# A change to a kernel

A Trainium2 kernel in Tile. Each change is traced through the code before it is run; then its result is given, and at the end why.

## The inputs

From the reference program:

~~~python
D_MODEL = 1024
BATCH = 1
SEQ = 256
DEPTH = 1
GRID_W = 64
CTX_LEN = 256
EPS = 1e-6
POS_BASE = 10000.0
N_MOD = 6
GLA_HEADS = 4
GLA_DK = 64
GLA_DV = 128
GLA_RANK = 16
GLA_GATE_NORM = 16.0
GLA_CHUNK = 64
GLA_QK_W = GLA_HEADS * GLA_DK
GLA_V_W = GLA_HEADS * GLA_DV
HY_WIDTH = D_MODEL - GLA_V_W
HY_ORDER = 2
HY_BANDS = 16
HY_EMB = 2 * HY_BANDS + 1
HY_HIDDEN = 64
HY_SHORT = 3
HY_MIN_DECAY = math.log(1e-2) / 1.5
HY_MAX_DECAY = math.log(1e-2) / 0.3
HY_FILTER_SCALE = 0.02
PROJ_SPLITS = (GLA_QK_W, 2 * GLA_QK_W, 2 * GLA_QK_W + GLA_V_W, 2 * GLA_QK_W + 2 * GLA_V_W,
               2 * GLA_QK_W + 2 * GLA_V_W + GLA_RANK, 2 * GLA_QK_W + 2 * GLA_V_W + 2 * GLA_RANK)
D_IN = 2 * GLA_QK_W + 2 * GLA_V_W + 2 * GLA_RANK + (HY_ORDER + 1) * HY_WIDTH
N_EXPERTS = 16
EC_FACTOR = 2
D_EXPERT = 1024
DEPTH_2 = 2
HEAD_DIM = 64
MLA_HEADS = 8
MLA_Q_RANK = 256
MLA_KV_RANK = 128
MLA_NOPE = 64
MLA_ROPE = 32
MLA_V = 64
DSA_HEADS = 4
IDX_HEADS = 8
IDX_DIM = 32
DIL_HEADS = 4
def setup_inputs(seed=0):
    out = dict(first_inputs(seed))
    for name, value in second_inputs(seed + 1).items():
        if name != "x":
            out[name + "_2"] = value
    return out
def setup_inputs(seed=0):
    import zlib
    import numpy as np
    out = dict(_drawn_inputs(seed))
    spreads = {}
    factors = {'c_ctx': 3.165,
     'norm_mix_g': 3.926,
     'gla_ba_f': 4.954,
     'gla_ba_b': 5.014,
     'gla_norm_g': 6.502,
     'hy_conv_b': 3.17,
     'hy_freq': 5.948,
     'norm_ffn_g': 4.985,
     'mla_q_norm_2': 8.0,
     'mla_kv_norm_2': 6.723,
     'router_group_b_2': 8.0,
     'router_expert_b_2': 8.0}
    for name, (base, spread) in spreads.items():
        noise = np.random.default_rng([zlib.crc32(name.encode()), seed]).standard_normal(out[name].shape)
        drawn = base * np.exp(spread * noise) if base else spread * noise
        out[name] = jnp.asarray(drawn.astype(out[name].dtype))
    for name, factor in factors.items():
        out[name] = (out[name] * factor).astype(out[name].dtype)
    return out
~~~

## The kernel

This version passes the check below. Parts that the changes do not touch are left out, as marked.

~~~python
import math
from contextlib import ExitStack, contextmanager, nullcontext
from collections import deque
from itertools import chain, cycle
import numpy as np
import concourse.bass as bass
import concourse.bacc as bacc
import concourse.tile as tile
from concourse import mybir
from concourse.bass_utils import run_bass_kernel_spmd
from concourse.masks import make_identity
F32 = mybir.dt.float32
BF = mybir.dt.bfloat16
# ... lines 14 to 20 left out
D = 1024
NRING = 3
NR = 9
NX = 4
RB1 = 9
RB2 = 7
ORDERED = {getattr(mybir.EngineType, e) for e in ("PE", "DVE", "Activation", "Pool")}
# ... lines 28 to 37 stand in the diff
ALPHA = (2.0 * 2) ** 0.25
TWO_PI = 2.0 * math.pi
C1 = 6.28125
C2 = float(np.float32(TWO_PI - C1))
DIL = (1, 4, 16)
ROOMS = (("HTh HTl", 2048), ("m2", 1024), ("lae", 512), ("modc dcy", 32), ("sc", 16), ("sel", 4),
# ... lines 44 to 59 left out
VEC2_OFF = {n: 16 * i for i, (n, _) in enumerate(VEC2_ROWS)}
def run(*gens, ratio=1):
    gens = list(gens)
    while gens:
        for i, g in enumerate(list(gens)):
            for _ in range(1 if i == 0 and len(gens) > 1 else ratio):
# ... lines 66 to 70 left out
def mix(a, b, n):
    i = 0
    for _ in a:
# ... lines 74 to 77 left out
def shape_constants():
# ... lines 79 to 115 left out
    mats = [Lf, Lf - Lf[:, reff], Lb, Lb - Lb[:, refb],
            (same & (s > tt)) * g, (same & (s < tt)) * g,
            (s > tt) * g, (s < tt) * g, np.full((128, 128), g),
            (s <= tt) * 1.0, np.ones((128, 128))]
# ... lines 120 to 129 left out
    c["masks"] = np.stack(ms, 0).reshape(4, 2, 128, 256).transpose(2, 0, 1, 3).reshape(128, 2048).astype(mybir.dt.np(BF))
# ... lines 131 to 133 left out
    sel = np.zeros((128, 2, 2), f)
    for nb in range(2):
        for base in (0, 64):
            for i in range(2):
                sel[base + 32 * nb + i, nb, i] = 1.0
    c["sel"] = sel.reshape(128, 4)
# ... lines 140 to 146 left out
class K:
    def __init__(self, ctx, tc, A, dbg=None):
# ... lines 149 to 153 left out
        for i in range(NR):
# ... lines 155 to 161 left out
    def room(self, i, shape, dt=F32, name="room"):
        if i == XT2:
            return self.b2.tile(shape, dt, name=name, tag="xT2")
        return (self.ring if i < NR else self.ring2 if i < NR + NX else self.ringb).tile(shape, dt, name=name, tag=f"w{i}")
# ... lines 166 to 176 left out
    def ps(self, name="ps", b=None, hold=False):
        while b is None or b in self.held:
# ... lines 179 to 183 left out
    def free(self, pt):
        self.held = {b: t for b, t in self.held.items() if t is not pt}
    def slot(self):
        self.rc = (self.rc + 1) % NRING
        return self.room(self.rc, [128, 2048], name="w")
# ... lines 189 to 200 left out
    def fetch(self, *where):
        for t in where:
            if isinstance(t, int):
                self.turn.append(t)
            self.where.append(t)
            self.fetch_one()
    def fetch_one(self):
# ... lines 208 to 210 left out
        while not self.where:
            t = self.turn.pop(0)
# ... lines 213 to 219 left out
    def next_w(self):
        if not self.ahead:
            self.fetch_one()
        return self.ahead.popleft()
    def split(self, hi, lo, src, scale=None, eng=None):
        nc = self.nc
        if scale is None:
            nc.scalar.activation(hi, src, AF.Copy)
            (eng or nc.vector).tensor_tensor(lo, src, hi.bitcast(F32), ALU.subtract)
        else:
            nc.scalar.activation(hi, src, AF.Copy, scale=scale)
            nc.vector.scalar_tensor_tensor(lo, src, scale, hi.bitcast(F32), op0=ALU.mult, op1=ALU.subtract)
# ... lines 232 to 242 left out
    def w_rows(self, *rows, room=None):
        t = self.slot() if room is None else room
# ... lines 245 to 250 left out
    def copy(self, out, in_, scale=None):
        self.flip ^= 1
        if self.flip:
            if scale is None:
# ... lines 255 to 257 left out
        else:
            self.nc.scalar.activation(out, in_, AF.Copy, scale=1.0 if scale is None else scale)
    def mm(self, out, lhsT, rhs, start=True, stop=True):
        self.nc.tensor.matmul(out, lhsT, rhs, start=start, stop=stop)
# ... lines 262 to 264 left out
    def rsq(self, v, scale, eps, name):
        y = self.small(list(v.shape), name + "y", dt=I32)
        for _ in self.rsq_steps(y, v, scale, eps, name):
            pass
        return y.bitcast(F32)
    def rsq_steps(self, y, v, scale, eps, name):
# ... lines 271 to 280 left out
        yield
        nc.vector.tensor_scalar(y, b, -1, 0x5f3759df - 2 ** 31, op0=ALU.mult, op1=ALU.add)
        yield
        y = y.bitcast(F32)
# ... lines 285 to 296 stand in the diff
                                              ap=[[0, 128], [1, n]]))
    def consts(self):
        nc, cp = self.nc, self.cp
        self.z6 = self.room(6, [128, 1664], name="mats")
        self.warm = self.m1.tile([128, 512], BF, name="warm")
        nc.vector.memset(self.warm, 0.0)
        pt = self.m1.tile([1, 1], F32, name="sin0")
        nc.scalar.activation(pt, self.warm[0:1, 0:1], AF.Sin)
# ... lines 305 to 310 left out
    def keep_warm(self, n, b=None):
        if not n:
            return
        pt = self.ps("warm", b)
        for _ in range(n):
            self.mm(pt, self.warm[:, 0:128], self.warm)
# ... lines 317 to 322 left out
    def consts_late(self):
        nc, A, cp = self.nc, self.A, self.cp
        self.identb = cp.tile([128, 128], BF, name="identb")
# ... lines 326 to 340 left out
    def mods_load(self):
# ... lines 342 to 347 left out
        self.sel = p.tile([128, 4], F32, name="sel")
        nc.gpsimd.dma_start(self.sel, A["k_sel"])
# ... lines 350 to 357 left out
    def mods(self, m, cols, room):
# ... lines 359 to 361 left out
        for kp in range(4):
            src = self.A["w_ada"][0, kp * 256:(kp + 1) * 256, m * D:(m + 1) * D].rearrange("(k p) c -> p k c", p=128)
            if room[kp] is None:
# ... lines 365 to 378 left out
        for nb in range(2):
# ... lines 380 to 384 left out
        for k in range(8):
            self.mm(pt[:, 2 * k:2 * k + 2], row[:, (k % 4) * 128:(k % 4 + 1) * 128],
                    self.sel[:, 2 * (k // 4):2 * (k // 4) + 2])
        nc.vector.tensor_copy(cols, pt[:, :16].rearrange("p (k i) -> p k i", i=2))
        yield
    def mods_x(self, mods, tags, ahead=()):
        nc, p, A = self.nc, self.m1, self.A
        accs, ahead = {}, deque(ahead)
        def load(m, kp):
            src = A["w_ada"][0, kp * 256:(kp + 1) * 256, m * D:(m + 1) * D].rearrange("(k p) c -> p k c", p=128)
            if not tags:
                w = self.w(src, [128, 2, D])
                if ahead:
                    self.fetch(*ahead.popleft())
# ... lines 399 to 402 left out
        def add(m, kp, out, wt):
            if kp == 0:
                accs[m] = p.tile([128, D], F32, name="modacc", tag=("idft", "modacc")[m % 2])
            acc = accs[m]
            for kk in range(2):
                c = self.siluc[:, 2 * kp + kk:2 * kp + kk + 1]
                if kp == kk == 0:
                    nc.vector.tensor_scalar(acc, wt[:, kk, :], c, None, op0=ALU.mult)
                else:
                    nc.vector.scalar_tensor_tensor(acc, wt[:, kk, :], c, acc, op0=ALU.mult, op1=ALU.add)
        def end(m, out):
            acc = accs[m]
            if out.shape[1] == 8:
                pt = self.ps("modt")
                for k in range(8):
                    self.mm(pt[:, k:k + 1], acc[:, k * 128:(k + 1) * 128], self.ones[:, 0:1])
                nc.vector.tensor_add(out.rearrange("p (n j) -> p n j", n=2), pt[:, :8].rearrange("p (n j) -> p n j", n=2),
                                     self.badaT[:, 2 * m:2 * m + 2])
            else:
                for nb in range(2):
                    r = 2 * m + nb
                    pt = self.ps("modb")
                    cs = slice(nb * 512, (nb + 1) * 512)
                    nc.vector.scalar_tensor_tensor(acc[0:12, cs], self.bada, self.ident[0:12, r:r + 1], acc[0:12, cs],
                                                   op0=ALU.mult, op1=ALU.add)
                    self.mm(pt, self.ones, acc[:, cs])
# ... lines 429 to 532 left out
    def mixer1(self):
# ... lines 534 to 537 left out
                m1.tile([128, n], F32, name="room", tag=tag)
# ... lines 539 to 542 left out
        room = [m1.tile([128, 2, D], F32, name="wmod", tag=t) for t in ("HTh", "Q8", "HTl")]
        room.append(self.room(4, [128, 2, D], name="wmod"))
        room = [[r[:, j] for j in range(2)] for r in room]
        room0 = [self.hip.tile([128, D], F32, name="wmod", tag="wl", bufs=3) for _ in range(3)]
        room0 += [m1.tile([128, D], F32, name="wmod", tag=t) for t in ("m2", "idft")]
        with self.tc.manual_schedule(engines={mybir.EngineType.PE}):
# ... lines 549 to 571 left out
            def stats():
                nc.gpsimd.tensor_add(x[:, 0], x[:, 0], pos[0])
                for nb in range(2):
                    cs = slice(nb * 512, (nb + 1) * 512)
# ... lines 576 to 645 left out
        def cols(pts):
# ... lines 647 to 653 left out
            def low(k0, wl):
                for k in range(2):
                    for c, i, pt in pts:
                        self.mm(pt, wl[:, k, c * 128:(c + 1) * 128], hTh[i][:, k0 + k], start=False,
                                stop=(k0 + k == 7))
                yield
            return high, low
        def toks(acc, tiles):
# ... lines 662 to 668 left out
            def low(k0, wl):
                for k in range(2):
                    for i in tiles:
                        ts = slice(i % 2 * 128, (i % 2 + 1) * 128)
                        self.mm(acc[i], hTh[i // 2][:, k0 + k, ts], wl[:, k], start=False, stop=(k0 + k == 7))
                yield
# ... lines 675 to 893 left out
        def gla_out(sct):
# ... lines 895 to 906 left out
            def outs(t):
                po = [self.ps("o") for _ in range(2)]
# ... lines 909 to 929 left out
            def transposed(t):
# ... lines 931 to 933 left out
                ts = slice(t * 128, (t + 1) * 128)
# ... lines 935 to 951 left out
        mats = self.z6[:, 0:1152].rearrange("p (m c) -> p m c", m=9)
        nc.sync.dma_start(mats, A["k_mats"][:, 0:1152].rearrange("p (m c) -> p m c", m=9))
        both = self.cp.tile([128, 2, 128], F32, name="tri")
# ... lines 955 to 960 stand in the diff
        nc.sync.dma_start(gm, A["k_glamask"].rearrange("p (a b) -> p a b", a=2))
        nc.sync.dma_start(wr, A["w_router"].rearrange("p (k e) -> p k e", k=8))
        wa = m1.tile([33, 512], F32, name="wa", tag="lae")
# ... lines 964 to 984 left out
        self.fetch(7, 3, 8)
# ... lines 986 to 1000 left out
        def w_out_hy():
            for k in (4, 5, 6, 7):
                wh, wl = self.halves(wo[k // 2][:, k % 2])
                for part in range(2):
                    for t in range(2):
                        ts = slice(t * 128, (t + 1) * 128)
                        for nb in range(2):
                            if k == 4 and part == 0:
                                po[t, nb] = self.ps("wo", 2 + 2 * t + nb)
                            cs = slice(nb * 512, (nb + 1) * 512)
                            if part == 0:
                                self.mm(po[t, nb], yTh[:, k, ts], wh[:, cs], start=(k == 4), stop=False)
                                self.mm(po[t, nb], yTl[:, k, ts], wh[:, cs], start=False, stop=False)
                            else:
                                self.mm(po[t, nb], yTh[:, k, ts], wl[:, cs], start=False, stop=False)
                        yield
        def w_out_gla():
# ... lines 1018 to 1023 left out
            def end(t, nb, ss):
                ts, cs, pt = slice(t * 128, (t + 1) * 128), slice(nb * 512, (nb + 1) * 512), po[t, nb]
                for k in range(4):
                    self.mm3(pt, (yTh[:, k, ts], yTl[:, k, ts]), [a[:, cs] for a in w[k]], start=False, stop=(k == 3))
                tm = m1.tile([128, 512], F32, name="wot", tag=("lae", "aT")[nb])
                nc.vector.tensor_mul(tm, pt, m2[:, cs])
                nc.vector.tensor_add(x[:, t, cs], x[:, t, cs], tm)
                nc.scalar.activation(tm, x[:, t, cs], AF.Square, accum_out=ss)
# ... lines 1032 to 1040 left out
        for k in range(8):
            self.mm(pt[:, 0:16], self.ones, wrb[:, k, 0:16], start=(k == 0), stop=(k == 7))
# ... lines 1043 to 1100 left out
    def moe1(self, order):
# ... lines 1102 to 1105 left out
            q.tile([128, 2048], F32, name="room", tag=tag)
        xh = self.b2.tile([128, 2, D], F32R, name="xh1", tag="y2")
        xl = self.b2.tile([128, 2, D], F32R, name="xl1", tag="xT2")
# ... lines 1109 to 1116 left out
        for t in range(2):
            tm = xr[:, t]
            r = self.rs[t].bitcast(F32)
            nc.scalar.activation(xh[:, t], x[:, t], AF.Copy, scale=r)
            nc.scalar.activation(tm, x[:, t], AF.Copy, scale=r)
            nc.gpsimd.tensor_tensor(xl[:, t], tm, xh[:, t].bitcast(F32), ALU.subtract)
# ... lines 1123 to 1130 left out
            nc.vector.match_replace(wk, m8, src, -1.0)
            src = wk
        self.keep_warm(W3)
# ... lines 1134 to 1145 stand in the diff
        xsTs, Gs, Ss = {}, {}, {}
        def gather(gg):
            S = q.tile([128, 2, 8, 32], F32R, name="S1", tag="y1")
            for t in range(2):
                nc.vector.tensor_tensor(S[:, t], self.iota[:, None, 32:64].to_broadcast([128, 8, 32]),
                                        key[:, t, 8 * gg:8 * gg + 8, None].to_broadcast([128, 8, 32]), ALU.is_equal)
            xsT = q.tile([128, 8, 256], F32, name="xsT1", tag="xsT1")
            Ss[gg] = S.rearrange("p t e c -> p t (e c)").bitcast(F32)
            for i in range(2):
                xsTs[2 * gg + i] = xsT[:, :, i * 128:(i + 1) * 128]
            Sv = S.rearrange("p t e c -> p t (e c)")
            for b in range(4):
                pt = self.ps("ga")
                for j in range(2):
                    k = 2 * b + j
                    for i, (src, t) in enumerate(((xh, 0), (xl, 0), (xh, 1), (xl, 1))):
                        self.mm(pt[:, j * 256:(j + 1) * 256], src[:, t, k * 128:(k + 1) * 128], Sv[:, t],
                                start=(i == 0), stop=(i == 3))
                for j in range(2):
                    k = 2 * b + j
                    if j:
                        nc.vector.tensor_scalar(xsT[:, k, :], pt[:, j * 256:(j + 1) * 256], self.scf[:, k:k + 1],
                                                self.mcf[:, 0, k:k + 1], op0=ALU.mult, op1=ALU.add)
                    else:
                        nc.scalar.activation(xsT[:, k, :], pt[:, j * 256:(j + 1) * 256], AF.Identity,
                                             scale=self.scf[:, k:k + 1], bias=self.mcf[:, 0, k:k + 1])
                yield
# ... lines 1173 to 1189 left out
        extra = [q.tile([128, 2048], F32, name="wx", tag=t) for t in ("dilf", "hh1")]
        self.ssx = self.sm.tile([128, 2, 2], F32, name="ssx")
        self.fetch(*range(NR, NR + 5), (self.rc + 1) % NRING, NR + 5, (self.rc + 2) % NRING, self.rc, *range(NR + 6, NR + RB1), *extra)
        first = gather(0)
        for _ in range(2):
            next(first)
        order.__exit__(None, None, None)
        for g in range(4):
# ... lines 1198 to 1200 left out
            pg = [self.ps("pg") for _ in range(2)]
            pu = [self.ps("pu") for _ in range(2)]
            for kp in range(4):
                for pp in (pg, pu):
                    wt = [self.next_w() for _ in range(4)]
                    for kk in range(2):
                        k = 2 * kp + kk
                        for nb in range(2):
                            for e in range(4):
                                self.mm(pp[nb][32 * e:32 * e + 32, :], xsT[:, k, e * 32:(e + 1) * 32],
# ... lines 1211 to 1226 left out
            if g == 1:
                run(gather(1))
                onehot(1)
            py = [self.ps("py") for _ in range(2)]
            for kp in range(4):
                wt = [self.next_w() for _ in range(4)]
# ... lines 1233 to 1239 left out
            for nb in range(2):
                cs = slice(nb * 512, (nb + 1) * 512)
                nc.vector.scalar_tensor_tensor(y[:, cs], py[nb], Gs[g][1], m5[:, cs], op0=ALU.mult, op1=ALU.mult)
# ... lines 1243 to 1254 left out
        room = self.z6[:, 1408:1608]
# ... lines 1256 to 1316 left out
    def mixer2(self, l, xtok, gain, bias, factors, rs, tok, o, p):
# ... lines 1318 to 1359 left out
        def proj(c0, c1):
            for c in range(c0, c1, 512):
                n = min(512, c1 - c)
                pts = [self.ps("pj2", hold=True) for _ in range(2)]
                def low(wl, k0, m, n, pts, c):
                    for t in range(2):
                        for k in range(m):
                            self.mm(pts[t][:, :n], xTh[:, k0 + k, t * 128:(t + 1) * 128], wl[:, k, :], start=False,
                                    stop=(k0 + k == 7))
                        if k0 + m == 8:
                            put(pts, c, n, t)
                    yield
# ... lines 1372 to 1477 left out
        def dsa_index():
# ... lines 1479 to 1494 left out
            for t in (1, 0):
# ... lines 1496 to 1498 left out
                acc = accs[t]
# ... lines 1500 to 1509 left out
        def dsa_top():
            for t in (1, 0):
                n = nk[t]
                acc = accs[t]
# ... lines 1514 to 1641 left out
        def w_o_first():
            for k in range(6):
# ... lines 1644 to 1646 left out
                for part in range(2):
                    for t in range(2):
                        ts = slice(t * 128, (t + 1) * 128)
                        for nb in range(2):
                            cs = slice(nb * 512, (nb + 1) * 512)
                            if part == 0:
                                self.mm(pts[t, nb], oTh[:, k, ts], wh[:, cs], start=(k == 0), stop=False)
                                self.mm(pts[t, nb], oTl[:, k, ts], wh[:, cs], start=False, stop=False)
                                yield
                            else:
                                self.mm(pts[t, nb], oTh[:, k, ts], wl[:, cs], start=False, stop=False)
# ... lines 1658 to 1677 left out
        self.fetch(8, 7)
# ... lines 1679 to 1697 left out
    def transposed(self, src, dst, scale, bias, parts):
        nc = self.nc
        def evac(pt, b, ts, eng):
            for j in range(4):
                k = 4 * b + j
                pv, sc = pt[:, j * 128:(j + 1) * 128], scale[:, k:k + 1]
                bi = None if bias is None else bias[:, k:k + 1]
                if eng == nc.vector:
                    eng.tensor_scalar(dst[:, k, ts], pv, sc, bi, op0=ALU.mult, **({} if bias is None else dict(op1=ALU.add)))
                else:
                    eng.activation(parts[0][:, k, ts], pv, AF.Copy if bias is None else AF.Identity, scale=sc,
                                   **({} if bias is None else dict(bias=bi)))
        tss = [slice(t * 128, (t + 1) * 128) for t in range(2)]
        for b in range(2):
            pts = [self.ps("xT") for _ in range(2)]
# ... lines 1713 to 1718 left out
            ks = slice(4 * b, 4 * b + 4)
            for t, eng in ((1, nc.gpsimd), (0, nc.vector)):
                eng.tensor_tensor(parts[1][:, ks, tss[t]], dst[:, ks, tss[t]], parts[0][:, ks, tss[t]].bitcast(F32),
                                  ALU.subtract)
    def route2_logits(self, l, s, y, sT, lg, o_trans, end):
# ... lines 1724 to 1739 left out
        def steps(g, n):
            for _ in range(n):
# ... lines 1742 to 1779 left out
        for t, (r, mean, _) in enumerate(norms):
            nc.vector.scalar_tensor_tensor(lg[:, t], self.rc1[:, l], mean, pls[t][:, 0:40], op0=ALU.mult, op1=ALU.add)
            nc.vector.scalar_tensor_tensor(lg[:, t], lg[:, t], r, self.rb[:, l], op0=ALU.mult, op1=ALU.add)
        return norms
    def route2(self, s, q, y, xh, xl, lg, norms):
        nc = self.nc
# ... lines 1786 to 1795 stand in the diff
            nc.vector.max(m8[:, t], lg[:, t, 0:8])
        for t in range(2):
            nc.vector.max_index(i8[:, t], m8[:, t], lg[:, t, 0:8])
        cold = q.tile([128, 2, 4], F32, name="cold")
        nc.vector.tensor_tensor(cold, self.iota[:, None, 0:4].to_broadcast([128, 2, 4]),
                                i8[:, :, 0:1].to_broadcast([128, 2, 4]), ALU.not_equal)
        nc.vector.scalar_tensor_tensor(le.rearrange("p t (g e) -> p t g e", g=4),
# ... lines 1803 to 1806 left out
        for t in range(2):
            nc.vector.max(m2[:, t], le[:, t])
        for t in range(2):
            nc.vector.max_index(i2[:, t], m2[:, t], le[:, t])
        oh = q.tile([128, 2, 2, 32], F32, name="oh")
# ... lines 1812 to 1824 stand in the diff
        count, room_ = le[:, 0], le[:, 1]
        nc.vector.tensor_copy(count, pp[:, 64:96])
# ... lines 1827 to 1833 stand in the diff
                js = slice(i, i + n // 2)
                tm = q.tile([128, n // 2, n], F32, name="picked")
                nc.vector.tensor_tensor(tm, perm[:, js], src[:, None, :].to_broadcast([128, n // 2, n]), ALU.mult)
                nc.vector.tensor_reduce(out[:, js], tm, axis=AX.X, op=ALU.add)
        def order():
            sc = q.tile([128, 32], F32, name="score")
            nc.vector.scalar_tensor_tensor(sc, count, 32.0, self.iota[:, 0:32], op0=ALU.mult, op1=ALU.subtract)
            for i in range(0, n, n // 2):
                js = slice(i, i + n // 2)
                tm = q.tile([128, n // 2, n], F32, name="picked")
                nc.vector.tensor_tensor(tm, sc[:, None, NS:].to_broadcast([128, n // 2, n]),
                                        sc[:, NS:][:, js, None].to_broadcast([128, n // 2, n]), ALU.is_gt)
                nc.vector.tensor_reduce(rank[:, js], tm, axis=AX.X, op=ALU.add)
            nc.vector.tensor_tensor(perm, self.iota[:, 0:n, None].to_broadcast([128, n, n]),
                                    rank[:, None, :].to_broadcast([128, n, n]), ALU.is_equal)
            idf = q.tile([128, 32], F32, name="score")[:, 0:n]
            pick(idf, self.iota[:, NS:32])
            nc.vector.tensor_copy(ids, idf)
            for t in range(2):
                pick(keyd[:, t], key[:, t, NS:])
        def gates():
            e4 = q.tile([128, 2, 4], F32, name="e4")
            nc.vector.tensor_tensor(e4, lg[:, :, 0:4], m8[:, :, 0:1].to_broadcast([128, 2, 4]), ALU.subtract)
# ... lines 1857 to 1861 left out
            nc.vector.tensor_tensor(w[:, 0], m2[:, :, 1], m2[:, :, 0], ALU.subtract)
# ... lines 1863 to 1867 left out
            for j in range(2):
                nc.vector.tensor_tensor(oh[:, :, j], oh[:, :, j], w[:, 2 + j, :, None].to_broadcast([128, 2, 32]), ALU.mult)
            nc.vector.tensor_add(gate, oh[:, :, 0], oh[:, :, 1])
            for t in range(2):
                pick(gated[:, t], gate[:, t, NS:])
            nc.vector.memset(room_[:, 0:NS], float(BIG))
            nc.vector.tensor_scalar(room_[:, NS:], rank, NB - 0.5, float(BIG - SMALL), op0=ALU.is_lt, op1=ALU.mult)
            nc.vector.tensor_scalar(room_[:, NS:], room_[:, NS:], float(SMALL), None, op0=ALU.add)
            cm = q.tile([128, 1 + ROUNDS], F32, name="cm")
            over = q.tile([128, 32], F32, name="score")
            nc.vector.tensor_tensor(over, count, room_, ALU.subtract)
            nc.vector.tensor_reduce(cm[:, 0:1], over, axis=AX.X, op=ALU.max)
            for j in range(ROUNDS):
                nc.vector.tensor_scalar(cm[:, 1 + j:2 + j], cm[:, 0:1], j * BIG + 0.5, None, op0=ALU.is_gt)
            nc.vector.tensor_reduce(cm[:, 0:1], cm[:, 1:], axis=AX.X, op=ALU.add)
            nc.vector.tensor_copy(nr, cm[:, 0:1])
# ... lines 1884 to 1889 stand in the diff
        return r
    def loads2(self, l, groups, ids=None):
        nc, A = self.nc, self.A
        named = {}
        def expert(i):
            if i < NS or ids is None:
                return i
            if i not in named:
                c = i - NS
                _, vs = nc.values_load_multi_w_load_instructions(
                    ids()[0:1, c:c + 4], [mybir.EngineType.SP], min_val=NS, max_val=31,
                    skip_runtime_bounds_check_because="they are a permutation of NS to 31, worked out from ranks that differ")
# ... lines 1902 to 1913 left out
            return d_[l, bass.ds(e, 1)].rearrange("o p (k c) -> p (o k) c", k=2)
        def gu(g):
            return [(lambda i=i, h=h: gu_src(i, h), [128, 4, 512]) for h in range(2) for i in groups[g][1]]
# ... lines 1917 to 1923 stand in the diff
        keys = (lambda t, i, m: r.all_keys[:, t, i:i + m]) if further else r.keys
        gate = (lambda t, i: r.all_gates[:, t, i:i + 1]) if further else r.gate
        xsTs, Ss, Gs = {}, {}, {}
        last = len(groups) - 1
        def gather(g0, then=None):
            gs = range(g0, min(g0 + 3, last + 1))
            m = 128 * len(gs)
            S = self.cp.tile([128, 2, 384], F32R, name="S2", tag="gb")
            xsT = q.tile([128, 8, 384], F32, name="xsT2", tag="xsT2")
            for t in range(2):
                g = g0
                while g in gs:
                    n, places = groups[g]
                    e = g
                    while e in gs and groups[e][0] == n and (further or (groups[e][1][0] < NS) == (places[0] < NS)):
                        e += 1
                    k = (e - g) * 128 // n
                    Sv = S[:, t, (g - g0) * 128:(e - g0) * 128].rearrange("p (e c) -> p e c", c=n)
                    nc.vector.tensor_tensor(Sv, self.iota[:, None, 32:32 + n].to_broadcast([128, k, n]),
                                            keys(t, places[0], k)[:, :, None].to_broadcast([128, k, n]), ALU.is_equal)
                    g = e
            for g in gs:
                c = slice((g - g0) * 128, (g - g0 + 1) * 128)
                Ss[g], xsTs[g] = S[:, :, c], xsT[:, :, c]
            if then:
                then()
            for k in range(8):
                pt = self.ps("ga2")[:, :m]
                for i, (src, t) in enumerate(((xh, 0), (xl, 0), (xh, 1), (xl, 1))):
                    self.mm(pt, src[:, t, k * 128:(k + 1) * 128], S[:, t, :m], start=(i == 0), stop=(i == 3))
                if k % 2:
                    nc.vector.tensor_scalar(xsT[:, k, :m], pt, g_col[:, k:k + 1], b_col[:, k:k + 1],
                                            op0=ALU.mult, op1=ALU.add)
                else:
                    nc.scalar.activation(xsT[:, k, :m], pt, AF.Identity, scale=g_col[:, k:k + 1],
                                         bias=b_col[:, k:k + 1])
        def onehot(g):
            n, places = groups[g]
            S = Ss.pop(g).bitcast(F32)
# ... lines 1963 to 1969 left out
            for j, i in enumerate(places):
                c = slice(n * j, n * j + n)
                for t in range(2):
# ... lines 1973 to 1982 stand in the diff
                for k in range(4 * h, 4 * h + 4):
                    for j, w in enumerate(wt):
                        c = slice(n * j, n * j + n)
                        self.mm(pg[c, :], xsT[:, k, c], w[:, k % 4, :], start=(k == 0), stop=(k == 7))
            hid = hids[g] = q.tile([128, 256], F32, name="hid2", tag="hid2", bufs=2)
            nc.scalar.activation(hid, pg[:, 0:256], AF.Silu)
            nc.vector.tensor_mul(hid, hid, pg[:, 256:512])
        def hid_transposed(g):
            hid = hids.pop(g)
# ... lines 1992 to 1994 left out
            hidT = q.tile([128, 2, 128], F32, name="hidT2", tag="hidT2")
            nc.vector.tensor_copy(hidT, pt[:, 0:256].rearrange("p (f s) -> p f s", f=2))
            return hidT
# ... lines 1998 to 2004 stand in the diff
                py = self.ps("py2")
                for f in range(2):
                    for j, w in enumerate(wd):
                        c = slice(n * j, n * j + n)
                        self.mm(py[c, :], hidT[:, f, c], w[:, f, nb * 512:(nb + 1) * 512], start=(f == 0), stop=(f == 1))
                c = slice(nb * 512, (nb + 1) * 512)
                nc.scalar.activation(yh[:, c], py, AF.Copy, scale=gs)
                nc.vector.scalar_tensor_tensor(yl[:, c], py, gs, yh[:, c].bitcast(F32), op0=ALU.mult, op1=ALU.subtract)
            ys[g] = (yh, yl)
        def scatter(g):
            G = Gs.pop(g)[0]
            yh, yl = ys.pop(g)
            for t in range(2):
                for nb in range(2):
                    pt = self.ps("sct2")
                    c = slice(nb * 512, (nb + 1) * 512)
                    Gv = G[:, t * 128:(t + 1) * 128]
                    self.mm(pt, Gv, yh[:, c], start=True, stop=False)
                    self.mm(pt, Gv, yl[:, c], start=False, stop=True)
# ... lines 2024 to 2041 stand in the diff
            next(residual)
        for g in range(last + 1):
            if g < last:
# ... lines 2045 to 2050 left out
            if g % 3 == 1 and g + 2 <= last:
                gather(g + 2)
# ... lines 2053 to 2069 left out
    def room2(self):
        if self.b2 is None:
            self.b2 = self.ctx.enter_context(self.tc.tile_pool(name="b2", bufs=1, reuse_waits="tile"))
            self.b2.tile([128, 2, D], F32, name="room", tag="y2")
            self.ring2 = self.ctx.enter_context(self.tc.tile_pool(name="ring2", bufs=1, reuse_waits="tile"))
            for i in range(NR, NR + NX):
                self.room(i, [128, 2048])
        return nullcontext()
    def block2(self, out):
# ... lines 2079 to 2087 left out
        for l in range(2):
# ... lines 2089 to 2112 left out
                norms = self.route2_logits(l, x, y, sT, lg, *ends)
                self.banks(range(8))
            with self.more_ring(RB2), tc.tile_pool(name=f"me{l}", bufs=1, reuse_waits="tile") as q:
                extra = [q.tile([128, 2048], F32, name="wx", tag="yhl2", bufs=2) for _ in range(2)]
# ... lines 2117 to 2123 stand in the diff
                    for nb in range(2):
                        cs = slice(nb * 512, (nb + 1) * 512)
                        r = q.tile([128, 2, 512], F32, name="gb2")
                        for i in range(2):
# ... lines 2128 to 2130 left out
                        for t in range(2):
                            ys = y[:, t, cs]
                            nc.vector.scalar_tensor_tensor(ys, ys, ALPHA, r[:, 0], op0=ALU.mult, op1=ALU.mult)
                            nc.vector.scalar_tensor_tensor(ys, r[:, 1], ALPHA, ys, op0=ALU.mult, op1=ALU.add)
                    yield
                res = residual()
                next(res)
                r = self.routes = self.route2(x, q, y, xh, xl, lg, norms)
                self.moe2_round(l, q, GROUPS, r, xh, xl, y, vc("ln1_g_2"), vc("ln1_b_2"), res, extra, order)
# ... lines 2140 to 2143 left out
                with tc.If(rv > 0):
                    key = r.all_keys
                    nc.vector.tensor_tensor(key, key, r.room[:, None, :].to_broadcast([128, 2, 32]), ALU.subtract)
                    nc.vector.tensor_scalar(key, key, float(BIG), None, op0=ALU.add)
                    with tc.For_i(0, rv, 1):
                        nc.vector.tensor_scalar(key, key, -float(BIG), None, op0=ALU.add)
                        self.moe2_round(l, q, FURTHER, r, xh, xl, y, vc("ln1_g_2"), vc("ln1_b_2"))
# ... lines 2151 to 2155 left out
            if l == 0:
                for cs in (slice(0, 512), slice(512, D)):
                    nc.scalar.activation(x[:, 0, cs], y[:, 0, cs], AF.Identity, scale=st[0][1], bias=nm)
                    nc.vector.tensor_scalar(x[:, 1, cs], y[:, 1, cs], st[1][0], st[1][1], op0=ALU.subtract, op1=ALU.mult)
# ... lines 2160 to 2163 left out
        nc.vector.scalar_tensor_tensor(x[:, 1], y[:, 1], st[1][0], gb[:, 0], op0=ALU.subtract, op1=ALU.mult)
        nc.vector.scalar_tensor_tensor(x[:, 1], x[:, 1], st[1][1], gb[:, 1], op0=ALU.mult, op1=ALU.add)
        nc.sync.dma_start(outv[:, 1], x[:, 1])
        for nb in range(2):
            cs = slice(nb * 512, (nb + 1) * 512)
            nc.vector.tensor_mul(x[:, 0, cs], x[:, 0, cs], gb[:, 0, cs])
            (nc.vector if nb else nc.gpsimd).tensor_add(x[:, 0, cs], x[:, 0, cs], gb[:, 1, cs])
            nc.sync.dma_start(outv[:, 0, cs], x[:, 0, cs])
# ... lines 2172 to 2181 left out
def layout(inputs):
# ... lines 2183 to 2185 left out
    def blocks(w, cuts):
        w = np.asarray(w).reshape(8, 128, -1).transpose(1, 0, 2)
        return np.concatenate([w[:, :, a:b].reshape(128, -1) for a, b in zip(cuts, cuts[1:])], axis=1)
    allin["w_in"] = blocks(inputs["w_in"][0], (0, 512, 1024, 1536, 1568, 2080, 2592, 3104))
    allin["w_in_2"] = np.stack([blocks(w, (0, 512, 1024, 1096, 1608, 2120, 2632, 3144, 3400)) for w in inputs["w_in_2"]])
    gu = [np.asarray(inputs[n]).reshape(2, 32, 2, 4, 128, 256) for n in ("expert_w_gate_2", "expert_w_up_2")]
    allin["expert_w_gate_up_2"] = np.stack(gu, axis=5).transpose(0, 1, 2, 4, 3, 5, 6).reshape(2, 32, 2, 128, 2048)
# ... lines 2193 to 2199 left out
    allin["vecs_2"] = np.concatenate([np.asarray(inputs[n]).reshape(16, 128) for n, _ in VEC2_ROWS])
# ... lines 2201 to 2230 left out
~~~

## The check

Each version is built for the chip and then run in the instruction-level simulator with its race detector on. The run must end, and the outputs must be finite and agree with the reference within bounds. A version can fail by a data race, a semaphore race, a deadlock, NaN or inf, wrong values, a read of memory that it has not written, or a refusal by the build. The simulator fills memory that was never written with NaN and refuses most reads of bytes that still belong to an earlier tile. Tile gives a tile its slot at its first write; tiles of one tag take their slots in the order in which the code first writes them, while other ready work may be reordered; a deadlock over slots is found when the kernel is built. The race detector takes semaphore waits and drains, with what follows from them, as order. Queue order serves between TensorE's matmuls and transposes, except in the row-tile case below; on another engine it does not order a compute instruction's write after an earlier compute instruction's read, whatever the distance. It also counts as data races, when nothing orders them, two engines on one PSUM bank and 32-partition quadrant, reads included; two matmuls from different row tiles of one tiling mode into one bank and quadrant; and two Pool instructions in which different Q7 cores both read or both write the same 16 partitions, the cores being counted from each operand's start partition. A wait on an engine's compute instruction covers its earlier compute instructions. Most reads of SBUF or PSUM bytes last written under another tensor's name are refused, padding included.

## Change 1, to the kernel above

~~~diff
--- before.py
+++ after.py
@@ -28,10 +28,10 @@
 XT2 = -1
 W1, W3, W4, W5, W6, V1, V2, V3 = 9, 16, 12, 4, 5, 2, 3, 2
 AHEAD = {7: (10,), 10: (3,), 11: (4, 9), 12: (11, 12), 13: (5, 6)}
-NS, NB, BIG, SMALL = 8, 4, 64, 32
+NS, NB, BIG, SMALL = 6, 6, 64, 32
 PAIRS = [(BIG, (i, i + 1)) for i in range(0, NS + NB, 2)]
 QUADS = [(SMALL, tuple(range(i, i + 4))) for i in range(NS + NB, 32, 4)]
-GROUPS = PAIRS[:4] + [QUADS[0], PAIRS[4], QUADS[1], PAIRS[5]] + QUADS[2:]
+GROUPS = PAIRS[:3] + [g for two in zip(QUADS, PAIRS[3:]) for g in two] + QUADS[3:]
 FURTHER = [(BIG, (i, i + 1)) for i in range(0, 32, 2)]
 A1, A2, A3 = 24, 8, 6
 ROUNDS = -(-(256 - SMALL) // BIG)
@@ -285,12 +285,14 @@
         z = self.small(sh, name + "z")
         for c2 in (1.0, 4.0, 256.0):
             if sh[-1] == 1:
-                nc.vector.scalar_tensor_tensor(z, y, t, y, op0=ALU.mult, op1=ALU.mult)
+                nc.vector.tensor_scalar(z, y, t, y, op0=ALU.mult, op1=ALU.mult)
+                yield
+                nc.vector.tensor_scalar(y, z, -3.0 * c2, y, op0=ALU.add, op1=ALU.mult)
             else:
                 nc.vector.tensor_mul(z, y, y)
                 nc.vector.tensor_mul(z, z, t)
-            yield
-            nc.vector.scalar_tensor_tensor(y, z, -3.0 * c2, y, op0=ALU.add, op1=ALU.mult)
+                yield
+                nc.vector.scalar_tensor_tensor(y, z, -3.0 * c2, y, op0=ALU.add, op1=ALU.mult)
             yield
     def bcast_row(self, dst, row_dram, n, eng=None):
         (eng or self.nc.gpsimd).dma_start(dst, bass.AP(tensor=row_dram.tensor, offset=row_dram.offset,
@@ -955,6 +957,7 @@
         nc.sync.dma_start(both, A["k_mats"][:, 1152:1408].rearrange("p (m c) -> p m c", m=2))
         self.tri, self.ones = both[:, 0], both[:, 1]
         self.warm = both.rearrange("p a b -> p (a b)").bitcast(BF)
+        self.trib, self.onesb = self.warm[:, 1:256:2], self.warm[:, 257:512:2]
         self.iota = self.cp.tile([128, 96], F32, name="iota")
         nc.sync.dma_start(self.iota, A["k_iota"])
         gm = m1.tile([128, 2, 128], U32, name="glam")
@@ -1134,12 +1137,12 @@
         pt = self.ps("sel")
         for t in range(2):
             self.tr(pt[:, t * 16:(t + 1) * 16], wk[:, t * 128:(t + 1) * 128])
-        sel = q.tile([128, 2, 16], F32, name="sel1")
+        sel = q.tile([128, 2, 16], BF, name="sel1")
         nc.vector.tensor_scalar(sel, pt[:, 0:32].rearrange("p (t e) -> p t e", t=2), 0.0, None, op0=ALU.is_lt)
         pp = self.ps("pos")
-        self.mm(pp[:, 0:16], self.tri, sel[:, 0, :])
-        self.mm(pp[:, 16:32], self.ones, sel[:, 0, :], start=True, stop=False)
-        self.mm(pp[:, 16:32], self.tri, sel[:, 1, :], start=False, stop=True)
+        self.mm(pp[:, 0:16], self.trib, sel[:, 0, :])
+        self.mm(pp[:, 16:32], self.onesb, sel[:, 0, :], start=True, stop=False)
+        self.mm(pp[:, 16:32], self.trib, sel[:, 1, :], start=False, stop=True)
         self.keep_warm(W5)
         key = q.tile([128, 2, 16], F32, name="key1")
         nc.vector.tensor_mul(key, sel, pp[:, 0:32].rearrange("p (t e) -> p t e", t=2))
@@ -1786,10 +1789,13 @@
         for t, (r, _, nm) in enumerate(norms):
             nc.scalar.activation(xh[:, t], s[:, t], AF.Identity, scale=r, bias=nm)
         nc.scalar.activation(y[:, 1], s[:, 1], AF.Identity, scale=r, bias=nm)
-        nc.gpsimd.tensor_tensor(xl[:, 0], y[:, 0], xh[:, 0].bitcast(F32), ALU.subtract)
-        nc.gpsimd.tensor_tensor(xl[:, 1, 0:512], y[:, 1, 0:512], xh[:, 1, 0:512].bitcast(F32), ALU.subtract)
+        def low(nb):
+            for t in range(2):
+                cs = slice(nb * 512, (nb + 1) * 512)
+                nc.vector.tensor_tensor(xl[:, t, cs], y[:, t, cs], xh[:, t, cs].bitcast(F32), ALU.subtract)
         room = self.cp.tile([128, 4, 2, 32], F32, name="routes", tag="wr")
-        le, sel, key, gate = [room[:, i] for i in range(4)]
+        le, free, key, gate = [room[:, i] for i in range(4)]
+        sel = free.rearrange("p t e -> p (t e)")[:, 0:32].bitcast(BF).rearrange("p (t e) -> p t e", t=2)
         m8 = q.tile([128, 2, 8], F32, name="rm8")
         i8 = q.tile([128, 2, 8], U32, name="ri8")
         for t in range(2):
@@ -1812,13 +1818,14 @@
         nc.vector.tensor_tensor(oh, self.iota[:, None, None, 0:32].to_broadcast([128, 2, 2, 32]),
                                 i2[:, :, 0:2, None].to_broadcast([128, 2, 2, 32]), ALU.is_equal)
         nc.vector.tensor_add(sel, oh[:, :, 0], oh[:, :, 1])
+        low(0)
         self.keep_warm(W4)
         pp = self.ps("pos2")
-        self.mm(pp[:, 0:32], self.tri, sel[:, 0, :])
-        self.mm(pp[:, 32:64], self.ones, sel[:, 0, :], start=True, stop=False)
-        self.mm(pp[:, 32:64], self.tri, sel[:, 1, :], start=False, stop=True)
-        self.mm(pp[:, 64:96], self.ones, sel[:, 0, :], start=True, stop=False)
-        self.mm(pp[:, 64:96], self.ones, sel[:, 1, :], start=False, stop=True)
+        self.mm(pp[:, 0:32], self.trib, sel[:, 0, :])
+        self.mm(pp[:, 32:64], self.onesb, sel[:, 0, :], start=True, stop=False)
+        self.mm(pp[:, 32:64], self.trib, sel[:, 1, :], start=False, stop=True)
+        self.mm(pp[:, 64:96], self.onesb, sel[:, 0, :], start=True, stop=False)
+        self.mm(pp[:, 64:96], self.onesb, sel[:, 1, :], start=False, stop=True)
         self.keep_warm(W6)
         nc.vector.tensor_mul(key, sel, pp[:, 0:64].rearrange("p (t e) -> p t e", t=2))
         nr = q.tile([128, 1], I32, name="nrounds")
@@ -1827,7 +1834,7 @@
         n = 32 - NS
         rank = q.tile([128, n], F32, name="rank")
         perm = q.tile([128, n, n], BF, name="perm")
-        keyd, gated = [q.tile([128, 2, n], F32, name=f"byrank{i}") for i in range(2)]
+        keyd, gated = free.rearrange("p t e -> p (t e)")[:, 0:2 * n].rearrange("p (t e) -> p t e", t=2), oh[:, :, 0, 0:n]
         ids = q.tile([128, n], I32, name="ids")
         def pick(out, src):
             for i in range(0, n, n // 2):
@@ -1884,6 +1891,7 @@
         class Routes:
             pass
         r = Routes()
+        r.low = lambda: low(1)
         r.order, r.gates, r.ids, r.rounds, r.all_keys, r.all_gates, r.room = order, gates, ids, nr, key, gate, room_
         r.keys = lambda t, i, m: key[:, t, i:i + m] if i < NS else keyd[:, t, i - NS:i - NS + m]
         r.gate = lambda t, i: gate[:, t, i:i + 1] if i < NS else gated[:, t, i - NS:i - NS + 1]
@@ -1917,7 +1925,10 @@
         def d(g):
             return [(lambda i=i: d_src(i), [128, 2, D]) for i in groups[g][1]]
         n = len(groups)
-        return gu(0) + [a for g in range(1, n) for a in gu(g) + d(g - 1)] + d(n - 1)
+        return gu(0) + [a for g in range(1, n) for a in (d(g - 1) + gu(g) if g == self.named_from(groups) else gu(g) + d(g - 1))] + \
+            d(n - 1)
+    def named_from(self, groups):
+        return None if groups is FURTHER else NS // 2
     def moe2_round(self, l, q, groups, r, xh, xl, acc, g_col, b_col, residual=None, extra=None, order=None):
         nc, A = self.nc, self.A
         further = groups is FURTHER
@@ -1973,10 +1984,12 @@
                     self.mm(pt[c, 0:1], S[:, t, c], gate(t, i), start=(t == 0), stop=(t == 1))
             nc.vector.tensor_copy(gs, pt[:, 0:1])
             Gs[g] = (G, gs)
-        hids, ys = {}, {}
+        hids, ys, wds = {}, {}, {}
         def gate_up(g):
             n, places = groups[g]
             xsT = xsTs.pop(g)
+            if g == self.named_from(groups):
+                wds[g - 1] = [self.next_w() for _ in groups[g - 1][1]]
             pg = self.ps("pg2")
             for h in range(2):
                 wt = [self.next_w() for _ in places]
@@ -1998,7 +2011,7 @@
         def down(g, hidT):
             n, places = groups[g]
             gs = Gs[g][1]
-            wd = [self.next_w() for _ in places]
+            wd = wds.pop(g, None) or [self.next_w() for _ in places]
             yhl = q.tile([128, 2, D], F32R, name="yhl2", tag="yhl2", bufs=2)
             yh, yl = yhl[:, 0], yhl[:, 1]
             for nb in range(2):
@@ -2024,18 +2037,18 @@
                     nc.vector.tensor_add(acc[:, t, c], acc[:, t, c], pt)
         if residual:
             a, b, c = [(self.rc + i) % NRING for i in range(3)]
-            self.fetch(b, NR + NX, c, *range(NR + NX + 1, NR + RB2), extra[0], a, XT2, extra[1])
+            self.fetch(b, NR + NX, c, *range(NR + NX + 1, NR + RB2), extra[0], a, XT2)
         else:
             self.plan(self.loads2(l, groups), 0)
             self.turn = [*range(NRING, NR + RB2), XT2]
-        gather(0, residual and (lambda: nc.vector.tensor_tensor(
-            xl[:, 1, 512:], acc[:, 1, 512:], xh[:, 1, 512:].bitcast(F32), ALU.subtract)))
+        gather(0, residual and r.low)
         if residual:
             next(residual)
             order.__exit__(None, None, None)
         gate_up(0)
         if residual:
             r.order()
+            self.fetch(extra[1])
             r.gates()
         onehot(0)
         if residual:
@@ -2117,7 +2130,7 @@
                 xh = q.tile([128, 2, D], F32R, name="xh")
                 xl = self.cp.tile([128, 2, D], F32R, name="xl", tag="x")
                 for tag, n, bufs in (("xsT2", 8 * 384, 1), ("G2", 256, 3), ("hid2", 256, 2), ("hidT2", 256, 1), ("oh", 128, 1),
-                                     ("perm", 288, 1), ("picked", 288, 1)):
+                                     ("perm", 338, 1), ("picked", 338, 1)):
                     q.tile([128, n], F32, name="room", tag=tag, bufs=bufs)
                 gb = [A["ln1_g_2"][l], A["ln1_b_2"][l]]
                 def residual():
~~~

### Trace

1. Hunks in order.
- Constants: `NS, NB` go from 8, 4 to 6, 6; `GROUPS` is rebuilt.
- `rsq_steps`: for width 1, `scalar_tensor_tensor` becomes `tensor_scalar` with pointer scalar `y`.
- `mixer1`: bf16 views `trib`, `onesb` of the cp tile `tri`.
- `moe1`: `sel` is bf16; position matmuls into `pp[:, 0:32]` use bf16.
- `route2`: `xl` is made on VectorE in `low(nb)`; `sel` becomes a bf16 view of `room[:, 1]`; `pp[:, 0:96]` is filled by bf16 matmuls; `keyd` reuses `free`, `gated` reuses `oh`; `r.low` is new.
- `loads2`, `gate_up`, `down`: down weights of group 2 move before group 3's gate/up weights.
- `moe2_round`: `extra[1]` is fetched after `r.order()`; `gather(0, r.low)`.
- `block2`: the tags `perm` and `picked` grow from 288 to 338 words.

2. Groups. `PAIRS` still has (0,1) to (10,11), six entries, and `QUADS` starts at 12, 16, 20, 24, 28. The new list is P0 P1 P2 Q0 P3 Q1 P4 Q2 P5 Q3 Q4: 11 groups covering 0 to 31 once. `NS // 2` = 3 is Q0, the first group outside 0 to 5. The pairs at ranks 0 to 5 have room 64, and `rank` compared with `NB - 0.5` = 5.5 gives exactly those six 64. Overflow rounds use `all_keys` less `room`, so coverage stays consistent.

3. Slices in `gather`. `gather(0)` takes P0 to P2: `e` runs to 3, k = 3*128//64 = 6, `key[:, t, 0:6]`, all below NS. `gather(3)` has sizes 32, 64, 32 and gives three separate runs. `gather(6)` has 64, 32, 64, again three. `gather(9)` takes Q3 and Q4, k = 8, `keyd[:, t, 18:26]`, the end of n = 26. `gather(3)` is traced at g = 1, after `r.order()` wrote `keyd`. Closed.

4. Shapes for n = 26. n // 2 = 13, so `range(0, 26, 13)` gives 0 and 13 and covers everything. `perm` is 26*26*2 = 1352 bytes; `picked` is 13*26*4 = 1352 bytes; 338 words are 1352 bytes. The id loads: Q0 c = 6, P3 c = 0 (naming four places as far as the loads go), Q1 c = 10, Q2 c = 14, P5 c = 4, Q3 c = 18, Q4 c = 22, so 22:26 ends at n. How names are stored is left out; any four-wide read starting at these c stays in bounds.

5. Space. `perm` and `picked` grow by 200 bytes each, `rank` and `ids` by 8 each; the two `byrank` tiles of 24*2*4 = 192 bytes disappear. Net +32 bytes before padding. The pool total cannot be formed from the printed lines, and growth is small.

6. `rsq_steps`. Could the new scalar form compute something else? Old: (y*t)*y. New: (y*t)*y with y as second pointer scalar. Then (z + imm)*y both ways. The old call already used `t` as a scalar, so the branch has one value per partition. `y` is an F32 bitcast, so two F32 pointer scalars meet the Trainium skill's same-dtype rule for VectorE; an immediate is fp32 beside any scalar. The skill warns of a stale read of a statistic by the next op's scalar operand with no semaphore; here Tile tracks the operands and generates the wait. Output `y` overlaps its own scalar one element wide, as the old form overlapped its input. Both branches still yield twice per pass.

7. bf16 views. `both` is 256 fp32, so `warm` is 512 bf16. The high half of each little-endian fp32 is the odd element: `1:256:2` gives 128 elements of `tri`, `257:512:2` gives 128 of `ones`. The matrices hold 0 and 1, whose low halves are zero, so the view is exact. The starts are 2-byte aligned, which the Trainium skill's SBUF page permits for bf16. The bytes are written by the DMA into `both`, same tile. Both operands of each matmul are bf16, sums reach at most 256 in fp32 PSUM, so counts are exact. `warm` is rebound before the new line, so the views do not point at the m1 tile.

8. `sel` in `moe1`. It is written by `is_lt` from PSUM to bf16 SBUF, values 0 and 1. `tensor_mul(key, sel, pp...)` has one PSUM tensor input, legal on VectorE. The start/stop pattern in `pp` is unchanged: each group closes before the next opens in the bank, so clearing bits harms no open sum.

9. `sel` and `keyd` in `free`. `sel` is 32 fp32 words = 64 bf16 = bytes 0 to 127, shape 2 by 32. `keyd` is words 0 to 51, bytes 0 to 207. Does `keyd` overwrite a live `sel`? Readers of `sel` are the five matmuls and the `key` product, all traced before `order()`; `order()` writes `keyd` last. One tile carries both, so Tile orders the write after both engines' reads, and names agree. Words 52 to 63 are never read.

10. `gated` in `oh`. `oh[:, :, 0, 0:26]` is written by `pick(gated[:, t], gate[:, t, NS:])`, whose source `gate` is `room[:, 3]`, not `oh`. The last reader of `oh` before that is `tensor_add(gate, ...)`, earlier in `gates`. `gated` must then live to the last `onehot`; the tag has one buffer of 128 words, and no printed line writes another tile under `oh`.

11. `low`. The old subtraction covered t=0 whole, t=1 in halves. `low(0)` and `low(1)` cover both halves of both t. Are the inputs changed in between? `residual()` scales `y`. `next(res)` precedes `route2`, where `y[:, 1]` is only then written; the second `next(residual)` comes after `gather(0, r.low)`. `low(1)` is traced before the gather matmuls that read `xl[:, t, 512:]`, `low(0)` before the earlier columns. `xl` takes the slot of tag `x` at `low(0)`, after the printed reads of `s` by ScalarE. No order is lost: Tile puts waits on those readers and on the `xh` writer.

12. Weight order. Plan: gu0 4, gu1 4, d0 2, gu2 4, d1 2, d2 2 = 18 loads that need no ids, then gu3. Consumption: `gate_up(3)` first takes two for group 2 into `wds[2]`, then eight; `down(2)` pops them. This matches `d(g - 1) + gu(g)`. For `FURTHER`, `named_from` is None and no g equals it; both plan and use keep the old order.

13. Is a named load traced before `ids` is written? The fetches before `gate_up(0)` are b, 13, c, 14, 15, extra[0], a, XT2: eight. The slots 3 to 12 are the ten that `AHEAD` and `fetch(8, 7)` name. If all ten hold expert weights, 18 loads precede `order()`, just the unnamed ones, and load 19, in `extra[1]`, is the first named one, after `r.order()` wrote `ids`. With fewer the margin is larger. The prefetching code is left out, but those slots bound the count at 18.

14. Deadlock. `extra[1]` now waits for `ids` through the SP register load. `order()` on VectorE needs `pp`, `iota` and `key` only, none of which needs a later SP load or a `yhl2` slot. `extra[0]`, then `extra[1]`, then `down`'s tiles keep the first-write order of `yhl2`. `extra[1]` is load 19 as before and still read in `gate_up(3)`, so the hold on that slot is no longer by group. Live loads at `gate_up(3)` are 17 to 26, ten, against 17 ring slots plus the extras; load 26 reuses a slot read long before. Closed.

15. Weighing. No fault was found. The riskiest new access is the `ids` read for the load into `extra[1]`; `self.fetch(extra[1])` standing after `r.order()`, with `d(g - 1) + gu(g)` at g = 3, closes it. Remaining doubt: the left-out prefetch lines, another user of `oh`, and a few hundred bytes of pool space. The forecast is a pass.

Verdict before the run: it passes the check (chance of passing: 84 in 100).

### Result

The version passed the check. It also gave the right result on a Trainium2 chip.

## Why change 1 passed

A near version read memory that it had not written, or went out of bounds:

~~~text
RuntimeError: Attempt to read data for sbuf tensor ids_5737 (id: 748) accessed memory that's uninitialized
~~~

From that version to this one:

~~~diff
--- before.py
+++ after.py
@@ -1926,5 +1926,8 @@
             return [(lambda i=i: d_src(i), [128, 2, D]) for i in groups[g][1]]
         n = len(groups)
-        return gu(0) + [a for g in range(1, n) for a in gu(g) + d(g - 1)] + d(n - 1)
+        return gu(0) + [a for g in range(1, n) for a in (d(g - 1) + gu(g) if g == self.named_from(groups) else gu(g) + d(g - 1))] + \
+            d(n - 1)
+    def named_from(self, groups):
+        return None if groups is FURTHER else NS // 2
     def moe2_round(self, l, q, groups, r, xh, xl, acc, g_col, b_col, residual=None, extra=None, order=None):
         nc, A = self.nc, self.A
@@ -1982,8 +1985,10 @@
             nc.vector.tensor_copy(gs, pt[:, 0:1])
             Gs[g] = (G, gs)
-        hids, ys = {}, {}
+        hids, ys, wds = {}, {}, {}
         def gate_up(g):
             n, places = groups[g]
             xsT = xsTs.pop(g)
+            if g == self.named_from(groups):
+                wds[g - 1] = [self.next_w() for _ in groups[g - 1][1]]
             pg = self.ps("pg2")
             for h in range(2):
@@ -2007,5 +2012,5 @@
             n, places = groups[g]
             gs = Gs[g][1]
-            wd = [self.next_w() for _ in places]
+            wd = wds.pop(g, None) or [self.next_w() for _ in places]
             yhl = q.tile([128, 2, D], F32R, name="yhl2", tag="yhl2", bufs=2)
             yh, yl = yhl[:, 0], yhl[:, 1]
@@ -2033,5 +2038,5 @@
         if residual:
             a, b, c = [(self.rc + i) % NRING for i in range(3)]
-            self.fetch(b, NR + NX, c, *range(NR + NX + 1, NR + RB2), extra[0], a, XT2, extra[1])
+            self.fetch(b, NR + NX, c, *range(NR + NX + 1, NR + RB2), extra[0], a, XT2)
         else:
             self.plan(self.loads2(l, groups), 0)
@@ -2044,4 +2049,5 @@
         if residual:
             r.order()
+            self.fetch(extra[1])
             r.gates()
         onehot(0)
~~~

The weak place is the boundary between weight loads that need no `ids` and those that do. With `NS` = 6, groups 0 to 2 need no `ids`. In the old order `gu(g) + d(g - 1)`, 4 + 4 + 2 + 4 + 2 = 16 loads come first, and load 17 already belongs to group 3, which is named through `ids`. `AHEAD` and `self.fetch(8, 7)` name ten slots (3 to 12). The residual fetch, with `extra[1]`, names nine more, so by that count 19 loads precede `r.order()`, which writes `ids`.

By that count, neither of the two edits made is enough alone. `d(g - 1) + gu(g)` at `NS // 2` = 3 moves group 2's two down loads forward, so 18 loads need no ids. Moving `extra[1]` behind `r.order()` leaves 10 + 8 = 18 before it. Load 19, the first named one, then follows the write. `wds[g - 1]` keeps consumption in step with the plan.

The near version lacks these lines, and its message reports uninitialized `ids_5737`. By the count, load 17 is the likely early reader. The message names only the tensor. The deciding rule, that `ids` must be written before it is read, comes from the check, and the message shows it enforced. Each edit alone was not run.

The trace in hindsight. The forecast was right. Steps 12 and 13 decided it: the count of 18 loads without ids against 10 + 8 fetched before `r.order()` recounts correctly, and the near version's message fits the same count, with 16 against 19. Step 13 rests on the left-out prefetch lines for its ten slots. Step 14's "load 26 reuses a slot read long before" was not traced through the slots. Step 5 could not form the pool total, and step 10 relied on no unseen tile under `oh`. The pass closes those doubts for the check, and the right result on the chip covers the run made there.

To carry over. When a change makes more loads depend on an index computed in the kernel, count the prefetches traced before that index is written against the loads in the plan that do not need it, and check that consumption follows the same new order.
